# A change to a kernel

A Trainium2 kernel in raw Bass for eight cores. Each change is traced through the code before it is run; then its result is given, and at the end why.

## The inputs

From the reference program:

~~~python
D_MODEL = 2048
BATCH = 4
SEQ = 2048
DEPTH = 1
N_META = 16
D_MIX = D_MODEL
D_LRU = D_MIX // 2
D_CONF = D_MIX - D_LRU
LRU_HEADS = 16
LRU_HEAD_DIM = D_LRU // LRU_HEADS
LRU_CONV_WIDTH = 4
CONF_KERNEL = 31
LRU_C = 8.0
EPS = 1e-6
IN_COLS = 2 * D_LRU + 3 * D_CONF
def setup_inputs(seed: int = 0) -> dict:
    key = jax.random.key(seed)
    ks = jax.random.split(key, 24)
    f32 = jnp.float32
    n = lambda k, shape, s: jax.random.normal(k, shape, f32) * s
    x = n(ks[0], (BATCH, SEQ, D_MODEL), 1.0)
    meta_tokens = n(ks[1], (N_META, D_MODEL), 1.0)
    pre_norm_w = 1.0 + n(ks[2], (DEPTH, D_MODEL), 0.02)
    post_norm_w = 1.0 + n(ks[3], (DEPTH, D_MODEL), 0.02)
    w_in = n(ks[4], (DEPTH, D_MODEL, IN_COLS), D_MODEL ** -0.5)
    b_in = n(ks[5], (DEPTH, IN_COLS), 0.01)
    lru_conv_w = n(ks[6], (DEPTH, LRU_CONV_WIDTH, D_LRU), LRU_CONV_WIDTH ** -0.5)
    lru_conv_b = n(ks[7], (DEPTH, D_LRU), 0.01)
    w_gate_a = n(ks[8], (DEPTH, LRU_HEADS, LRU_HEAD_DIM, LRU_HEAD_DIM), LRU_HEAD_DIM ** -0.5)
    b_gate_a = n(ks[9], (DEPTH, D_LRU), 0.01)
    w_gate_x = n(ks[10], (DEPTH, LRU_HEADS, LRU_HEAD_DIM, LRU_HEAD_DIM), LRU_HEAD_DIM ** -0.5)
    b_gate_x = n(ks[11], (DEPTH, D_LRU), 0.01)
    a_c = jax.random.uniform(ks[12], (DEPTH, D_LRU), f32, 0.9, 0.999)
    a0 = a_c ** (1.0 / LRU_C)
    lru_lambda = jnp.log(a0) - jnp.log1p(-a0)
    conf_dw_w = n(ks[13], (DEPTH, CONF_KERNEL, D_CONF), CONF_KERNEL ** -0.5)
    conf_dw_b = n(ks[14], (DEPTH, D_CONF), 0.01)
    conf_ln_w = 1.0 + n(ks[15], (DEPTH, D_CONF), 0.02)
    conf_ln_b = n(ks[16], (DEPTH, D_CONF), 0.01)
    conf_pw_w = n(ks[17], (DEPTH, D_CONF, D_CONF), D_CONF ** -0.5)
    conf_pw_b = n(ks[18], (DEPTH, D_CONF), 0.01)
    w_out = n(ks[19], (DEPTH, D_MIX, D_MODEL), D_MIX ** -0.5)
    return {
        "x": x, "meta_tokens": meta_tokens,
        "pre_norm_w": pre_norm_w, "post_norm_w": post_norm_w,
        "w_in": w_in, "b_in": b_in,
        "lru_conv_w": lru_conv_w, "lru_conv_b": lru_conv_b,
        "w_gate_a": w_gate_a, "b_gate_a": b_gate_a,
        "w_gate_x": w_gate_x, "b_gate_x": b_gate_x,
        "lru_lambda": lru_lambda,
        "conf_dw_w": conf_dw_w, "conf_dw_b": conf_dw_b,
        "conf_ln_w": conf_ln_w, "conf_ln_b": conf_ln_b,
        "conf_pw_w": conf_pw_w, "conf_pw_b": conf_pw_b,
        "w_out": w_out,
    }
~~~

## The kernel

This version passes the check below. Parts that the changes do not touch are left out, as marked.

~~~python
import contextlib
import numpy as np
import concourse.bass as bass
import concourse.mybir as mybir
from concourse.bass_utils import run_bass_kernel_spmd
F32 = mybir.dt.float32
BF16 = mybir.dt.bfloat16
I32 = mybir.dt.int32
ALU = mybir.AluOpType
AF = mybir.ActivationFunctionType
AX = mybir.AxisListType
D = 2048
DC = 1024
# ... lines 14 to 16 left out
KT = 16
NWIN = 6
NQ = 8
PT = [(0, 348), (348, 346), (694, 346)]
OT = [(0, 512), (512, 512)]
GC_BANK = [0, 1, 2, 5]
# ... lines 23 to 42 stand in the diff
    return (1, h) if j == 2 else (j - 1, h)
def u_bank(j, h):
    if j < 2:
        return {(0, 0): 0, (1, 0): 2, (0, 1): 4, (1, 1): 0}[(j, h)]
    return 0 if h == 1 else 2
def chain_n(own, j, t):
    return 5 * j + (3 if own else 0) + t + 1
CHAIN = []
for _s in range(9):
    if _s > 0:
        CHAIN += [("cv", True, _s - 1, 0), ("cv", True, _s - 1, 1), ("r", True, _s - 1, 0), ("i", True, _s - 1, 0),
                  ("r", True, _s - 1, 1), ("i", True, _s - 1, 1)]
    if _s < 8:
        CHAIN += [("cv", False, _s, 0), ("cv", False, _s, 1), ("cv", False, _s, 2), ("r", False, _s, 0),
# ... lines 57 to 67 stand in the diff
    if n < 0:
        return {-3: (S.a_ub, u_n(7, 1)), -2: (S.v_v, u_n(7, 1)), -1: (S.a_ub, u_n(7, 0))}[n]
    j, i = n // 7, n % 7
    if i < 3:
        return S.v_xp, 3 * j + i + 1
    if i < 5:
        return S.a_g, 2 * j + i - 2
    return S.v_xo, 2 * j + i - 4
def win_q(kind, j):
    return {"ub": 2 * j, "ua": 2 * j + 1, "x": 16 + 2 * j, "g": 17 + 2 * j, "gc": 32 + j}[kind]
WIN_COL = ([c for j in range(8) for c in (24 + j, 16 + j)] + [c for j in range(8) for c in (j, 8 + j)]
           + list(range(32, 40)))
def win_free(S, q):
    if q < 16:
        return (S.t_ubh if q % 2 == 0 else S.t_uah), q // 2 + 1
    if q < 32:
        return (S.t_xo if q % 2 == 0 else S.t_g), 2 * ((q - 16) // 2) + 2
    return S.t_gc, 2 * (q - 32) + 2
def build_program():
    nc = bass.Bass("TRN2", target_bir_lowering=False)
    def din(name, shape):
        return nc.dram_tensor(name, list(shape), F32, kind="ExternalInput").ap()
# ... lines 90 to 94 left out
    pw_d = din("pw_w", (DC, DC))
# ... lines 96 to 101 left out
    out_d = nc.dram_tensor("out", [TO, D], F32, kind="ExternalOutput").ap()
    vd_d = nc.dram_tensor("vd", [DC, NQ, 132], BF16, kind="Internal").ap()
# ... lines 104 to 120 left out
    with stack:
        S = Sems()
# ... lines 123 to 128 left out
        def place(name, dims, dt, off=None):
            n = int(np.prod(dims)) * (2 if dt == BF16 else 4)
            if off is None:
                off = at[0]
                at[0] = off + (n + 31) // 32 * 32
            assert off % 4 == 0 and off + n <= SB_BYTES, (name, off, n)
            t = nc.alloc_sbuf_tensor_at(name, [128] + list(dims), dt, offset=base + off)
            return t.ap()
        vecs = place("vecs", (512,), F32)
        ident = place("ident", (128,), BF16)
        onesblk = place("onesblk", (128,), BF16)
        MU = place("mu", (128,), F32)
# ... lines 141 to 148 stand in the diff
        iota_g = place("iota_g", (128,), F32, cb0 + 1536)
        iota_h = place("iota_h", (128,), F32, cb0 + 2048)
        row1 = place("row1", (128,), F32, cb0 + 2560)
        wg0 = at[0]
        wga = place("wga", (8, 128), BF16)
# ... lines 154 to 159 left out
        HNT = place("hnt", (KT, TO), BF16)
        hntp0 = at[0]
        HNTP = place("hntp", (KT, TP), BF16)
        win0 = at[0]
        WIN = [place("win%d" % i, (KT, 128), BF16) for i in range(NWIN)]
# ... lines 165 to 177 left out
        XL = [place("xl%d" % i, (2080,), BF16) for i in range(2)]
# ... lines 179 to 196 left out
        PW = [place("pw%d" % i, (DC,), BF16, hntp0 + 16384 + i * 2048) for i in range(8)]
        ST = place("st", (8, NQ, 128), BF16, dg0)
        TT = [place("tt0", (NQ, 8, 16), BF16, dg0 + 16384), place("tt1", (NQ, 8, 16), BF16, to0 + 12288)]
        WHOME = ([wx0, cb0, dg40, dg40 + 4096, wg0]
                 + [win0 + (win_q("gc", m) % NWIN) * 4096 for m in range(2, 7)] + [cv0 + m * 4096 for m in range(6)])
        XE = [place("xe%d" % i, (D,), F32, hnt0 + i * 16384) for i in range(2)]
        OUTT = [place("outt%d" % i, (D,), F32, hnt0 + 8192 + i * 16384) for i in range(2)]
        NPOST = place("npost", (D,), F32, tp0)
        JK2 = place("jk2", (512,), BF16, to0 + 8192)
        WOUT = [place("wout%d" % i, (D,), BF16, WHOME[i]) for i in range(16)]
        PSB = [nc.alloc_psum_tensor("ps%d" % b, [128, 512], F32).ap() for b in range(8)]
        PST = [PSB[b].bitcast(BF16).rearrange("p (a b) -> p a b", a=8) for b in range(8)]
# ... lines 209 to 218 left out
        ORS = [vcol("osq", 7 * i + 6) for i in range(8)]
# ... lines 220 to 225 left out
        d_xe = [S.d_xe0, S.d_xe1]
        d_out = [S.d_out0, S.d_out1]
# ... lines 228 to 231 left out
        TB = 6
# ... lines 233 to 241 left out
        def _(e):
            def transposes(i):
# ... lines 244 to 246 left out
                else:
                    e.wait_ge(S.a_tr, i)
                    e.wait_ge(S.v_tr, i)
                n = rows(i)
                for k in range(KT):
                    ins = e.transpose(out=PST[TB + k // 8][:, k % 8, 0:n],
                                      in_=HNB[i % 3][0:n, k * 128:(k + 1) * 128], identity=ident[0:n, 0:n])
                ins.then_inc(S.t_tr, 1)
            def win_wait(q):
                e.wait_ge(d_win[q % NWIN], 16 * (q // NWIN + 1))
            def proj(q, out, rhs, k0=0, k1=KT):
                for k in range(k0, k1):
                    ins = e.matmul(out, lhsT=WIN[q % NWIN][:, k, :], rhs=rhs(k), start=(k == 0), stop=(k == KT - 1))
                return ins
            def glu_part(kind, j, i, n=1):
                e.wait_ge(S.a_tr, i + n)
                e.wait_ge(S.v_tr, i + n)
                h, o = i // 4, 128 * (i % 4)
                if i == 4 and j == 1:
                    e.wait_ge(S.a_ub if kind == "ub" else S.v_v, u_n(0, 0))
                q = win_q(kind, j)
                win_wait(q)
                ins = proj(q, PSB[u_bank(j, h) + (kind == "ua")][:, o:o + 128 * n],
                           lambda k: HNT[:, k, 128 * i:128 * (i + n)])
                if (i + n) % 4 == 0:
                    ins.then_inc(S.t_ub if kind == "ub" else S.t_ua, 1)
            def ub(j, h):
                e.wait_ge(S.a_ub, u_n(*u_before(j, h)))
                win_wait(win_q("ub", j))
                proj(win_q("ub", j), PSB[u_bank(j, h)], lambda k: HNT[:, k, 512 * h:512 * h + 512]).then_inc(S.t_ub, 1)
            def ua(j, h):
                e.wait_ge(S.v_v, u_n(*u_before(j, h)))
                win_wait(win_q("ua", j))
                proj(win_q("ua", j), PSB[u_bank(j, h) + 1], lambda k: HNT[:, k, 512 * h:512 * h + 512]).then_inc(S.t_ua, 1)
            def halo(j):
                e.wait_ge(S.a_tr, 9)
                e.wait_ge(S.v_tr, 9)
                if j > 0:
                    e.wait_ge(S.a_ubh, j)
                else:
                    e.wait_ge(S.a_ub, u_n(0, 1))
                proj(win_q("ub", j), PSB[4][:, 0:32], lambda k: HNTP[:, k, 1008:1040]).then_inc(S.t_ubh, 1)
                if j > 0:
                    e.wait_ge(S.v_vh, j)
                else:
                    e.wait_ge(S.v_v, u_n(0, 1))
                proj(win_q("ua", j), PSB[5][:, 0:32], lambda k: HNTP[:, k, 1008:1040]).then_inc(S.t_uah, 1)
            e.wait_ge(S.d_npre, 16)
            e.wait_ge(S.v_row, 1)
            for b in range(4):
                e.matmul(PSB[b], lhsT=row1[0:1, :], rhs=NROW[0:1, 512 * b:512 * b + 512], start=True,
                         stop=True).then_inc(S.t_np, 1)
            transposes(0)
            glu_part("ub", 0, 0)
            glu_part("ua", 0, 0)
            transposes(1)
            glu_part("ub", 0, 1)
            glu_part("ua", 0, 1)
            glu_part("ub", 1, 0, 2)
            transposes(2)
            glu_part("ub", 0, 2)
            glu_part("ua", 0, 2)
            transposes(3)
            glu_part("ub", 1, 2)
            glu_part("ua", 1, 0, 3)
# ... lines 312 to 317 stand in the diff
            halo(0)
# ... lines 319 to 326 stand in the diff
                ua(j, 1)
                if T_AT[j][1] is not None:
                    transposes(T_AT[j][1])
                halo(j)
            def slot_bank(n):
                sem, v = slot_free(S, n - 3)
                e.wait_ge(sem, v)
                return PSB[n % 3]
            def xp(j, t, k0=0, k1=KT):
                c0, n = PT[t]
                g = 7 * j + t
                bank = slot_bank(g) if k0 == 0 else PSB[g % 3]
                win_wait(win_q("x", j))
                ins = proj(win_q("x", j), bank[:, 0:n], lambda k: HNTP[:, k, c0:c0 + n], k0, k1)
                if k1 == KT:
                    ins.then_inc(S.t_xp, 1)
            def gate_g(j, h):
                bank = slot_bank(7 * j + 3 + h)
                win_wait(win_q("g", j))
                proj(win_q("g", j), bank, lambda k: HNT[:, k, 512 * h:512 * h + 512]).then_inc(S.t_g, 1)
            def xo(j, h, k0, k1):
                g = 7 * j + 5 + h
                bank = slot_bank(g) if k0 == 0 else PSB[g % 3]
                ins = proj(win_q("x", j), bank, lambda k: HNT[:, k, 512 * h:512 * h + 512], k0, k1)
                if k1 == KT:
                    ins.then_inc(S.t_xo, 1)
            def conv4(own, j, t):
# ... lines 354 to 357 left out
                if own:
                    e.wait_ge(S.v_xo, 2 * j + 2)
# ... lines 360 to 363 left out
                b = PSB[chain_bank("cv", own, j, t)]
                for k in range(4):
                    ins = e.matmul(b[:, 0:n], lhsT=dg4[:, j * 4 + k, :], rhs=XL[j % 2][:, o + k:o + k + n],
                                   start=(k == 0), stop=(k == 3))
                ins.then_inc(S.t_cv, 1)
            def gates(own, j, t):
                t0, n = (OT if own else PT)[t]
                xcb = XCBO if own else XCBP
                e.wait_ge(S.p_xcb, chain_n(own, j, t))
                sem, v = chain_free(S, "r", own, j, t)
                e.wait_ge(sem, v)
                e.matmul(PSB[chain_bank("r", own, j, t)][:, 0:n], lhsT=wga[:, j, :], rhs=xcb[:, t0:t0 + n],
                         start=True, stop=True).then_inc(S.t_ga, 1)
                sem, v = chain_free(S, "i", own, j, t)
                e.wait_ge(sem, v)
                e.matmul(PSB[chain_bank("i", own, j, t)][:, 0:n], lhsT=wgx[:, j, :], rhs=xcb[:, t0:t0 + n],
                         start=True, stop=True).then_inc(S.t_gx, 1)
            def conv31(g4):
                e.wait_ge(d_dg[g4 % 2], 16 * (g4 // 2 + 1))
                e.wait_ge(d_vp[g4 // 4], 128)
                if g4 == 0:
                    e.wait_ge(S.v_vh, 8)
                else:
                    e.wait_ge(S.v_c, g4)
                for i in range(4):
                    for m in range(5):
                        ins = e.matmul(PSB[5][:, 128 * i:128 * i + 128],
                                       lhsT=DG[g4 % 2][:, 40 * i + 8 * m:40 * i + 8 * m + 8, :].rearrange("p a b -> p (a b)"),
# ... lines 392 to 405 stand in the diff
            e.wait_ge(S.v_tr, 17)
            e.wait_ge(S.d_dg4, 16)
            e.wait_ge(S.v_xlz, 2)
            e.wait_ge(S.d_wga, 16)
            e.wait_ge(S.d_wgx, 16)
# ... lines 411 to 434 left out
                xo(j, 1, 8, KT)
                gates(False, j, 2)
                stats(2 * j)
                conv31(2 * j + 1)
            def turn_tokens(a):
# ... lines 440 to 446 stand in the diff
                ins.then_inc(S.t_t1, 1)
            def turn_channels(a):
                e.wait_ge(S.v_t1, a + 1)
                if a == 0:
                    e.wait_ge(S.a_r, 40)
                    e.wait_ge(S.a_i, 40)
                if a >= 2:
                    e.wait_ge(S.v_t2, a - 1)
                for q in range(NQ):
                    ins = e.transpose(out=PST[3 + a % 2][:, q, :], in_=TT[a % 2][:, q, :, :].rearrange("n g c -> n (g c)"),
                                      identity=ident)
                ins.then_inc(S.t_t2, 1)
            for m in range(16):
# ... lines 460 to 463 left out
                elif m == 3:
                    e.wait_ge(S.v_c, 16)
                else:
                    e.wait_ge(S.a_gc, m - 3)
                win_wait(win_q("gc", j))
                proj(win_q("gc", j), PSB[GC_BANK[m % 4]], lambda k: HNT[:, k, 512 * h:512 * h + 512]).then_inc(S.t_gc, 1)
# ... lines 470 to 473 left out
                elif m == 1:
                    gates(True, 7, 0)
                elif m == 2:
# ... lines 477 to 482 left out
            e.wait_ge(S.v_t2, 8)
            for m in range(16):
                hh, co = m // 8, m % 8
                if 4 <= m < 8:
                    e.wait_ge(S.a_gc, 9 + m)
                elif m >= 8:
                    e.wait_ge(S.v_pw, m - 7)
                for ci in range(8):
                    ins = e.matmul(PSB[PW_BANK[m % 8]], lhsT=PW[ci][:, co * 128:(co + 1) * 128],
                                   rhs=ST[:, ci, 4 * hh:4 * hh + 4, :].rearrange("p a b -> p (a b)"), start=(ci == 0), stop=(ci == 7))
                ins.then_inc(S.t_pw, 1)
            e.wait_ge(S.v_yl, 8)
            e.wait_ge(S.v_pw, 16)
            def outproj(i, dsl, cc):
                y = YL if cc < 8 else YC
                return e.matmul(PSB[(i % 2) * 4 + dsl], lhsT=y[:, cc % 8, i * 128:(i + 1) * 128],
                                rhs=WOUT[cc][:, dsl * 512:(dsl + 1) * 512], start=(cc == 0), stop=(cc == 15))
            for cc in range(15):
                if cc % 4 == 0:
                    e.wait_ge(d_wout[cc // 4], 64)
                for dsl in range(4):
                    outproj(0, dsl, cc)
            for dsl in range(4):
                outproj(0, dsl, 15).then_inc(S.t_op, 1)
# ... lines 507 to 513 stand in the diff
        @block.scalar
        def _(e):
            def squares(i):
                e.wait_ge(d_x[i % 4], 16 * (i // 4 + 1))
                if i > 0:
                    e.wait_ge(S.a_sq, i)
                n = rows(i)
                e.activation(out=JK[0:n, :], in_=XS[i % 4][0:n, :], func=AF.Square, accum_out=SQ[i]).then_inc(S.a_sq, 1)
            def root(i):
                e.wait_ge(S.v_sd, i + 1)
                e.activation(out=SD[i], in_=SD[i], func=AF.Sqrt).then_inc(S.a_sd, 1)
            def copy_t(i):
                e.wait_ge(S.t_tr, i + 1)
                dst, n = tr_dst(i, 0)
                e.activation(out=dst, in_=PST[TB][:, :, 0:n], func=AF.Copy).then_inc(S.a_tr, 1)
            def sigmoid_b(j, h):
                e.wait_ge(S.t_ub, u_n(j, h))
                if j >= 2:
                    e.wait_ge(S.v_v, u_n(j - 2, h))
                e.activation(out=SG[j % 2][:, 32 + 512 * h:544 + 512 * h], in_=PSB[u_bank(j, h)], func=AF.Sigmoid,
                             bias=vcol("b_in", 24 + j)).then_inc(S.a_ub, 1)
            def sigmoid_h(j):
                e.wait_ge(S.t_ubh, j + 1)
                if j >= 2:
                    e.wait_ge(S.v_vh, j - 1)
                e.activation(out=SG[j % 2][:, 0:32], in_=PSB[4][:, 0:32], func=AF.Sigmoid,
                             bias=vcol("b_in", 24 + j)).then_inc(S.a_ubh, 1)
            e.wait_ge(S.v_one, 1)
# ... lines 542 to 547 left out
                root(i)
            sigmoid_b(0, 0)
            sigmoid_b(1, 0)
            for i in range(6, 9):
                squares(i)
                copy_t(i - 1)
# ... lines 554 to 559 stand in the diff
            sigmoid_h(0)
# ... lines 561 to 567 stand in the diff
            copy_t(9)
            sigmoid_h(2)
            root(11)
            root(12)
            for j in (3, 4):
                sigmoid_b(j, 0)
                squares(13 + 2 * (j - 3))
                sigmoid_b(j, 1)
# ... lines 576 to 581 left out
            sigmoid_b(5, 0)
            sigmoid_b(5, 1)
# ... lines 584 to 586 left out
            sigmoid_b(6, 0)
            sigmoid_b(6, 1)
            copy_t(16)
            sigmoid_h(6)
            sigmoid_b(7, 0)
            sigmoid_b(7, 1)
            sigmoid_h(7)
            e.activation(out=vcol("tmp", 0, 8), in_=vcol("lam", 0, 8), func=AF.Exp, scale=-1.0).then_inc(S.a_lam, 1)
            e.wait_ge(S.a_lam, 1)
            e.activation(out=vcol("tmp", 0, 8), in_=vcol("tmp", 0, 8), func=AF.Ln, bias=vcol("one")).then_inc(S.a_lam, 1)
            def gate_r(own, j, t):
# ... lines 598 to 603 left out
                e.wait_ge(S.t_ga, chain_n(own, j, t))
                e.activation(out=(RO if own else RP)[:, t0:t0 + n], in_=PSB[chain_bank("r", own, j, t)][:, 0:n],
                             func=AF.Tanh, bias=vcol("hga", j), scale=0.5).then_inc(S.a_r, 1)
            def gate_i(own, j, t):
# ... lines 608 to 610 left out
                e.wait_ge(S.t_gx, chain_n(own, j, t))
                e.activation(out=(IO if own else IP)[:, t0:t0 + n], in_=PSB[chain_bank("i", own, j, t)][:, 0:n],
                             func=AF.Tanh, bias=vcol("hgx", j), scale=0.5).then_inc(S.a_i, 1)
            def decay(own, j):
# ... lines 615 to 617 left out
                e.wait_ge(S.a_r, last)
                e.activation(out=x, in_=r, func=AF.Exp, scale=vcol("cexp", j), bias=vcol("cexp", j)).then_inc(S.a_m2, 1)
                e.activation(out=r, in_=r, func=AF.Exp, scale=vcol("ch", j), bias=vcol("ch", j)).then_inc(S.a_a, 1)
            def mult(own, j):
                x = XO if own else XP
                e.wait_ge(S.a_m2, 2 * j + (2 if own else 1))
                e.activation(out=x, in_=x, func=AF.Sqrt, bias=vcol("qtr"), scale=-0.25).then_inc(S.a_m, 1)
            def silu_g(j, h):
                e.wait_ge(S.t_g, 2 * j + h + 1)
                e.activation(out=YL[:, j, 512 * h:512 * h + 512], in_=PSB[(7 * j + 3 + h) % 3], func=AF.Silu,
                             bias=vcol("b_in", 8 + j)).then_inc(S.a_g, 1)
            def casts(g4):
                e.wait_ge(S.v_c, g4 + 1)
# ... lines 631 to 638 stand in the diff
                if j > 0:
                    casts(2 * j - 1)
                    decay(False, j - 1)
                    gate_r(True, j - 1, 0)
                    gate_i(True, j - 1, 0)
                    gate_r(True, j - 1, 1)
# ... lines 645 to 647 left out
                if j > 0:
                    mult(False, j - 1)
                    mult(True, j - 1)
# ... lines 651 to 658 left out
            def silu_gc(m):
                j, h = m // 2, m % 2
                e.wait_ge(S.t_gc, m + 1)
                e.activation(out=YC[:, j, 512 * h:512 * h + 512], in_=PSB[GC_BANK[m % 4]], func=AF.Silu,
                             bias=vcol("b_in", 32 + j)).then_inc(S.a_gc, 1)
# ... lines 664 to 670 left out
            e.wait_ge(S.v_var, 1)
            e.activation(out=MSQ, in_=MSQ, func=AF.Ln, bias=vcol("eps")).then_inc(S.a_ln, 1)
            e.wait_ge(S.a_ln, 1)
            e.activation(out=RSTD, in_=MSQ, func=AF.Exp, scale=-0.5).then_inc(S.a_rstd, 1)
            def silu_s(a):
                e.wait_ge(S.v_cn, a + 1)
                for g in range(8 * a, 8 * a + 8):
                    e.activation(out=SP_[:, g, :], in_=C[:, g, :], func=AF.Silu, bias=vcol("lnbP", g),
                                 scale=vcol("lnwP", g)).then_inc(S.a_s, 1)
# ... lines 680 to 686 left out
            mult(False, 7)
            mult(True, 7)
            for m in range(12, 16):
                silu_gc(m)
            for i in range(8):
                for dsl in range(4):
                    e.wait_ge(S.t_op, 4 * i + dsl + 1)
                    if i == 0 and dsl == 0:
                        e.wait_ge(S.v_yl, 8)
                    else:
                        e.wait_ge(S.a_osq, 4 * i + dsl)
                    e.activation(out=JK2, in_=PSB[(i % 2) * 4 + dsl], func=AF.Square,
                                 accum_out=OSQ[i][:, dsl:dsl + 1]).then_inc(S.a_osq, 1)
                e.wait_ge(S.v_sd2, i + 1)
                e.activation(out=OSD[i], in_=OSD[i], func=AF.Sqrt).then_inc(S.a_sd2, 1)
        @block.vector
        def _(e):
            e.memset(row1, 1.0).then_inc(S.v_row, 1)
            e.memset(vcol("one"), 1.0).then_inc(S.v_one, 1)
            e.wait_ge(S.p_iota, 1)
# ... lines 707 to 709 left out
            e.wait_ge(S.p_iota, 2)
# ... lines 711 to 714 left out
            e.scalar_tensor_tensor(out=onesblk, in0=iota_g, scalar=0.5, in1=iota_h, op0=ALU.is_lt,
                                   op1=ALU.mult).then_inc(S.v_set, 1)
# ... lines 717 to 719 left out
            e.wait_ge(S.d_vecs, 16)
            e.tensor_scalar(out=vcol("hga", 0, 8), in0=vcol("bga", 0, 8), scalar1=0.5, scalar2=None,
                            op0=ALU.mult).then_inc(S.v_set, 1)
            e.tensor_scalar(out=vcol("hgx", 0, 8), in0=vcol("bgx", 0, 8), scalar1=0.5, scalar2=None,
                            op0=ALU.mult).then_inc(S.v_set, 1)
            def prep(i):
                e.wait_ge(S.a_sq, i + 1)
                e.tensor_scalar(out=SD[i], in0=SQ[i], scalar1=1.0 / D, scalar2=EPS, op0=ALU.mult,
                                op1=ALU.add).then_inc(S.v_sd, 1)
            def scale(i):
                n = rows(i)
                e.wait_ge(S.a_sd, i + 1)
                e.reciprocal(out=RS[i], in_=SD[i]).then_inc(S.v_rs, 1)
                if i >= 3:
                    e.wait_ge(S.t_tr, i - 2)
                e.wait_ge(S.v_rs, i + 1)
                e.scalar_tensor_tensor(out=HNB[i % 3][0:n, :], in0=XS[i % 4][0:n, :], scalar=RS[i], in1=NPRE[0:n, :],
                                       op0=ALU.mult, op1=ALU.mult).then_inc(S.v_hb, 1)
            def copy_t(i):
                e.wait_ge(S.t_tr, i + 1)
                dst, n = tr_dst(i, 8)
                e.tensor_copy(out=dst, in_=PST[TB + 1][:, :, 0:n]).then_inc(S.v_tr, 1)
            def glu(j, h):
                e.wait_ge(S.t_ua, u_n(j, h))
                e.wait_ge(S.a_ub, u_n(j, h))
                if j >= 3:
                    e.wait_ge(d_vd[j % 3], 16 * (j // 3))
                e.scalar_tensor_tensor(out=V[j % 3][:, 4 * h:4 * h + 4, 4:132],
                                       in0=PSB[u_bank(j, h) + 1].rearrange("p (q n) -> p q n", q=4),
                                       scalar=vcol("b_in", 16 + j),
                                       in1=SG[j % 2][:, 32 + 512 * h:544 + 512 * h].rearrange("p (q n) -> p q n", q=4),
                                       op0=ALU.add, op1=ALU.mult).then_inc(S.v_v, 1)
            def glu_h(j):
                e.wait_ge(S.t_uah, j + 1)
                e.wait_ge(S.a_ubh, j + 1)
                if j >= 3:
                    e.wait_ge(d_vd[j % 3], 16 * (j // 3))
                e.scalar_tensor_tensor(out=V[j % 3][:, :, 0:4], in0=PSB[5][:, 0:32].rearrange("p (n q) -> p q n", q=8),
                                       scalar=vcol("b_in", 16 + j),
                                       in1=SG[j % 2][:, 0:32].rearrange("p (n q) -> p q n", q=8),
                                       op0=ALU.add, op1=ALU.mult).then_inc(S.v_vh, 1)
                e.wait_ge(S.v_vh, j + 1)
                e.tensor_scalar(out=V[j % 3][:, :, 0:2], in0=V[j % 3][:, :, 0:2], scalar1=vcol("flag"), scalar2=None,
                                op0=ALU.mult).then_inc(S.v_vfix, 1)
            for b in range(4):
                e.wait_ge(S.t_np, b + 1)
                e.tensor_copy(out=NPRE[:, 512 * b:512 * b + 512], in_=PSB[b]).then_inc(S.v_np, 1)
            e.wait_ge(S.v_np, 4)
# ... lines 768 to 771 left out
                copy_t(i - 1)
                scale(i)
            glu(0, 0)
            glu(1, 0)
            for i in range(6, 9):
# ... lines 777 to 782 stand in the diff
            e.wait_ge(S.d_flag, 16)
            glu_h(0)
            glu_h(1)
            prep(9)
# ... lines 787 to 793 stand in the diff
            glu(2, 1)
            glu_h(2)
            scale(11)
            scale(12)
            for j in (3, 4):
                i = 13 + 2 * (j - 3)
                glu(j, 0)
                prep(i)
                copy_t(10 + 2 * (j - 3))
                glu(j, 1)
# ... lines 804 to 808 left out
            glu(5, 0)
            copy_t(14)
            glu(5, 1)
            copy_t(15)
            glu_h(5)
            glu(6, 0)
            copy_t(16)
            glu(6, 1)
            glu_h(6)
            e.memset(XL[0][:, 0:4], 0.0).then_inc(S.v_xlz, 1)
            e.memset(XL[1][:, 0:4], 0.0).then_inc(S.v_xlz, 1)
            glu(7, 0)
            glu(7, 1)
            glu_h(7)
            e.wait_ge(S.a_lam, 2)
            e.tensor_scalar(out=vcol("cexp", 0, 8), in0=vcol("tmp", 0, 8), scalar1=-8.0, scalar2=None,
                            op0=ALU.mult).then_inc(S.v_set, 1)
            e.tensor_scalar(out=vcol("ch", 0, 8), in0=vcol("tmp", 0, 8), scalar1=-4.0, scalar2=None,
                            op0=ALU.mult).then_inc(S.v_set, 1)
            def evac_xp(j, t):
                c0, n = PT[t]
                e.wait_ge(S.t_xp, 3 * j + t + 1)
                if j >= 2 and t == 0:
                    e.wait_ge(S.t_cv, chain_n(True, j - 2, 1))
                e.tensor_scalar(out=XL[j % 2][:, 3 + c0:3 + c0 + n], in0=PSB[(7 * j + t) % 3][:, 0:n],
                                scalar1=vcol("b_in", j), scalar2=None, op0=ALU.add).then_inc(S.v_xp, 1)
                if t == 2:
                    e.wait_ge(S.v_xp, 3 * j + t + 1)
                    e.tensor_scalar(out=XL[j % 2][:, 1024:1027], in0=XL[j % 2][:, 1024:1027], scalar1=vcol("flag"),
                                    scalar2=None, op0=ALU.mult).then_inc(S.v_xfix, 1)
            def evac_xo(j, h):
                e.wait_ge(S.t_xo, 2 * j + h + 1)
                nat = XL[j % 2][:, 3 + TP:3 + TP + TO].rearrange("p (n q) -> p n q", q=NQ)
                e.tensor_scalar(out=nat[:, :, 4 * h:4 * h + 4],
                                in0=PSB[(7 * j + 5 + h) % 3].rearrange("p (q n) -> p n q", q=4),
                                scalar1=vcol("b_in", j), scalar2=None, op0=ALU.add).then_inc(S.v_xo, 1)
            def evac_xc(own, j, t):
                t0, n = (OT if own else PT)[t]
                e.wait_ge(S.t_cv, chain_n(own, j, t))
# ... lines 848 to 851 left out
                e.tensor_scalar(out=(XO if own else XP)[:, t0:t0 + n], in0=PSB[chain_bank("cv", own, j, t)][:, 0:n],
                                scalar1=vcol("lcb", j), scalar2=None, op0=ALU.add).then_inc(S.v_xc, 1)
            def gate_in(own, j, t):
                t0, n = (OT if own else PT)[t]
                e.wait_ge(S.a_i, chain_n(own, j, t))
                e.wait_ge(S.v_xc, chain_n(own, j, t))
                i, x = (IO, XO) if own else (IP, XP)
                e.scalar_tensor_tensor(out=i[:, t0:t0 + n], in0=i[:, t0:t0 + n], scalar=1.0, in1=x[:, t0:t0 + n],
                                       op0=ALU.add, op1=ALU.mult).then_inc(S.v_i, 1)
# ... lines 861 to 865 left out
            def scan_p(j):
                e.wait_ge(S.v_u, 2 * j + 1)
                e.wait_ge(S.a_a, 2 * j + 1)
                e.tensor_tensor_scan(out=IP[:, 0:1024], data0=RP[:, 0:1024], data1=IP[:, 0:1024], initial=0.0,
                                     op0=ALU.mult, op1=ALU.add).then_inc(S.v_hin, 1)
                e.wait_ge(S.v_hin, 3 * j + 1)
                e.tensor_scalar(out=vcol("hin", j), in0=IP[:, 1023:1024], scalar1=vcol("flag"), scalar2=None,
                                op0=ALU.mult).then_inc(S.v_hin, 1)
                e.wait_ge(S.v_hin, 3 * j + 2)
                e.tensor_tensor_scan(out=IP[:, 1024:TP], data0=RP[:, 1024:TP], data1=IP[:, 1024:TP],
                                     initial=vcol("hin", j), op0=ALU.mult, op1=ALU.add).then_inc(S.v_hin, 1)
                e.wait_ge(S.v_hin, 3 * j + 3)
                e.tensor_copy(out=vcol("hst", j), in_=IP[:, TP - 1:TP]).then_inc(S.v_hst, 1)
            def scan_o(j):
                e.wait_ge(S.v_u, 2 * j + 2)
                e.wait_ge(S.a_a, 2 * j + 2)
                e.wait_ge(S.v_hst, j + 1)
                e.tensor_tensor_scan(out=IO, data0=RO, data1=IO, initial=vcol("hst", j), op0=ALU.mult,
                                     op1=ALU.add).then_inc(S.v_scan, 1)
            def y_lru(j):
                e.wait_ge(S.v_scan, j + 1)
                e.wait_ge(S.a_g, 2 * j + 2)
                y = YL[:, j, :].rearrange("p (q n) -> p q n", q=NQ)
                e.tensor_tensor(out=y, in0=IO.rearrange("p (n q) -> p q n", q=NQ), in1=y, op=ALU.mult).then_inc(S.v_yl, 1)
            def evac_c(g4):
                e.wait_ge(S.t_c31, g4 + 1)
                if g4 == 0:
                    e.wait_ge(S.d_vd0, 48)
                    e.wait_ge(S.d_vd1, 48)
                    e.wait_ge(S.d_vd2, 32)
                e.tensor_tensor(out=C[:, 4 * g4:4 * g4 + 4, :], in0=PSB[5].rearrange("p (a b) -> p a b", a=4),
                                in1=vcol("cdbP", 4 * g4, 4).unsqueeze(2).broadcast_to([128, 4, 128]),
                                op=ALU.add).then_inc(S.v_c, 1)
# ... lines 899 to 930 left out
            evac_c(15)
            evac_xc(True, 7, 0)
            evac_xc(True, 7, 1)
            e.wait_ge(S.t_sq, 16)
            e.tensor_scalar(out=MU, in0=PSB[6][:, 0:128], scalar1=1.0 / DC, scalar2=None, op0=ALU.mult).then_inc(S.v_mu, 1)
# ... lines 936 to 942 stand in the diff
                    e.wait_ge(S.a_c2, 16)
                cc = C[:, 8 * a:8 * a + 8, :]
                e.tensor_tensor(out=cc, in0=cc, in1=MU.unsqueeze(1).broadcast_to([128, 8, 128]),
                                op=ALU.subtract).then_inc(S.v_sub, 1)
            def norm(a):
                e.wait_ge(S.a_rstd, 1)
                e.wait_ge(S.v_sub, a + 1)
                cc = C[:, 8 * a:8 * a + 8, :]
                e.tensor_tensor(out=cc, in0=cc, in1=RSTD.unsqueeze(1).broadcast_to([128, 8, 128]),
                                op=ALU.mult).then_inc(S.v_cn, 1)
# ... lines 953 to 963 left out
            def evac_t1(a):
                e.wait_ge(S.t_t1, a + 1)
                if a >= 2:
                    e.wait_ge(S.t_t2, a - 1)
                e.tensor_copy(out=TT[a % 2].rearrange("n q g c -> n g q c"),
                              in_=PST[6 + a % 2].rearrange("n g (q c) -> n g q c", q=NQ)).then_inc(S.v_t1, 1)
            def evac_t2(a):
                e.wait_ge(S.t_t2, a + 1)
                e.tensor_copy(out=ST[:, a, :, :], in_=PST[3 + a % 2]).then_inc(S.v_t2, 1)
# ... lines 973 to 981 left out
            y_lru(7)
            for m in range(16):
                hh, co = m // 8, m % 8
                e.wait_ge(S.t_pw, m + 1)
                e.wait_ge(S.a_gc, 16)
# ... lines 987 to 1003 stand in the diff
                e.tensor_scalar(out=OSD[i], in0=OTOT[i], scalar1=1.0 / D, scalar2=EPS, op0=ALU.mult,
                                op1=ALU.add).then_inc(S.v_sd2, 1)
# ... lines 1006 to 1021 stand in the diff
                if q >= NWIN:
                    sem, v = win_free(S, q - NWIN)
                    e.wait_ge(sem, v)
                e.dma_start(out=WIN[q % NWIN], in_=win_d[WIN_COL[q]]).then_inc(d_win[q % NWIN], 16)
            def load_wout(cc):
                e.dma_start(out=WOUT[cc], in_=wout_d[cc * 128:(cc + 1) * 128, :]).then_inc(d_wout[cc // 4], 16)
            def cast_xc(own, j, t):
                t0, n = (OT if own else PT)[t]
                e.wait_ge(S.v_xc, chain_n(own, j, t))
                e.tensor_copy(out=(XCBO if own else XCBP)[:, t0:t0 + n],
                              in_=(XO if own else XP)[:, t0:t0 + n]).then_inc(S.p_xcb, 1)
            def taps(g4):
                if g4 >= 2:
                    e.wait_ge(S.t_c31, g4 - 1)
                e.dma_start(out=DG[g4 % 2], in_=taps_d[g4].rearrange("p (a b) -> p a b", b=16)).then_inc(d_dg[g4 % 2], 16)
            e.iota(iota_i, pattern=[[1, 128]], base=0, channel_multiplier=-1).then_inc(S.p_iota, 1)
            e.iota(iota_b, pattern=[[16, 8], [0, 16]], base=0, channel_multiplier=-1).then_inc(S.p_iota, 1)
            e.wait_ge(S.d_vecs, 16)
            load_win(0)
            e.wait_ge(S.d_x0, 16)
# ... lines 1042 to 1047 left out
            e.dma_start(out=wga, in_=wga_d).then_inc(S.d_wga, 16)
            e.dma_start(out=wgx, in_=wgx_d).then_inc(S.d_wgx, 16)
            e.dma_start(out=dg4, in_=dg4_d).then_inc(S.d_dg4, 16)
# ... lines 1051 to 1053 left out
            e.wait_ge(S.a_sq, 17)
# ... lines 1055 to 1074 left out
            e.wait_ge(S.t_xp, 24)
# ... lines 1076 to 1081 left out
            e.wait_ge(S.t_sq, 16)
            load_wout(1)
            e.wait_ge(S.t_cv, 40)
            load_wout(2)
            load_wout(3)
            e.wait_ge(S.t_gx, 40)
            load_wout(4)
            e.wait_ge(S.t_gc, 6)
            load_wout(5)
            for m in range(4):
                e.wait_ge(S.t_gc, 2 * (3 + m) + 2)
                load_wout(6 + m)
                if m < 3:
# ... lines 1095 to 1107 stand in the diff
                if i >= 4:
                    e.wait_ge(S.a_sq, i - 3)
                    e.wait_ge(S.v_hb, i - 3)
                if 2 <= i < 8:
                    e.wait_ge(d_x[(i - 2) % 4], 16 * ((i - 2) // 4 + 1))
                e.dma_start(out=XS[i % 4][0:rows(i), :], in_=x_src(i)).then_inc(d_x[i % 4], 16)
            def ship_v(j):
                e.wait_ge(S.v_v, u_n(j, 1))
                e.wait_ge(S.v_vfix, j + 1)
                e.dma_start(out=vd_d[128 * j:128 * j + 128], in_=V[j % 3]).then_inc(d_vd[j % 3], 16)
            def fetch_v(pair):
                for j in (2 * pair, 2 * pair + 1):
                    e.wait_ge(d_vd[j % 3], 16 * (j // 3 + 1))
                for q in range(NQ):
                    e.dma_start(out=VP[16 * q:16 * q + 16, 16 * pair:16 * pair + 16, :],
                                in_=vd_q[q, :, 16 * pair:16 * pair + 16, :]).then_inc(d_vp[pair], 16)
            e.dma_start(out=vecs[:, 0:NVEC], in_=vec_d[:, 0:NVEC]).then_inc(S.d_vecs, 16)
            e.dma_start(out=NROW[0:1, :], in_=npre_d).then_inc(S.d_npre, 16)
            load_x(0)
            load_x(1)
            e.dma_start(out=vcol("flag"), in_=flag_d).then_inc(S.d_flag, 16)
            for i in range(2, 13):
                load_x(i)
            ship_v(0)
# ... lines 1132 to 1141 stand in the diff
            ship_v(5)
            fetch_v(2)
            ship_v(6)
            ship_v(7)
            fetch_v(3)
            e.wait_ge(S.d_wout3, 64)
            e.wait_ge(S.v_hst, 8)
            e.dma_start(out=NPOST, in_=npost_d).then_inc(S.d_npost, 16)
            e.wait_ge(S.t_gc, 16)
            for i in range(2):
                e.dma_start(out=XE[i], in_=xo_q[i]).then_inc(d_xe[i], 16)
# ... lines 1153 to 1162 stand in the diff
            e.wait_ge(S.d_out0, 256)
            e.wait_ge(S.d_out1, 256)
    return nc
_CACHE = {}
def _layout(inp):
    f = np.float32
# ... lines 1169 to 1217 left out
    for core in range(8):
# ... lines 1219 to 1238 left out
    for core in range(8):
# ... lines 1240 to 1242 left out
~~~

## The check

Each version is built for the chip and then run in the instruction-level simulator with its race detector on. The run must end, and the outputs must be finite and agree with the reference within bounds. A version can fail by a data race, a semaphore race, a deadlock, NaN or inf, wrong values, a read of memory that it has not written, or a refusal by the build. The simulator fills memory that was never written with NaN and refuses most reads of bytes that still belong to an earlier tile.

## Change 1, to the kernel above

~~~diff
--- before.py
+++ after.py
@@ -23,20 +23,20 @@
 PW_BANK = [3, 4, 6, 7, 0, 1, 2, 5]
 NT = 17
 SEMS = (
-    "t_t1 t_t2 v_t1 v_t2 v_one d_vd2 v_xo d_dg4 d_wout0 d_wout1 d_wout2 d_wout3 d_dg0 d_dg1 t_np v_np v_row d_x0 d_x1 d_x2 d_x3 d_vecs d_flag d_npre d_wga d_wgx "
+    "v_on t_t1 t_t2 v_t1 v_t2 v_one d_vd2 v_xo d_dg4 d_wout0 d_wout1 d_wout2 d_wout3 d_dg0 d_dg1 t_np v_np v_row d_x0 d_x1 d_x2 d_x3 d_vecs d_flag d_npre d_wga d_wgx "
     "d_win0 d_win1 d_win2 d_win3 d_win4 d_win5 d_pw d_npost d_xe0 d_xe1 d_out0 d_out1 "
     "d_vd0 d_vd1 d_vp0 d_vp1 d_vp2 d_vp3 "
-    "p_iota p_xcb p_res "
+    "p_iota p_xcb "
     "v_set v_sd v_rs v_hb v_tr v_v v_vh v_vfix v_xp v_xfix v_xc v_i v_u v_hin v_hst v_scan v_yl v_c "
-    "v_mu v_msq v_var v_sub v_cn v_pw v_tot v_sd2 v_rs2 v_ot v_res v_xlz "
-    "a_lam a_sq a_sd a_tr a_ub a_ubh a_r a_i a_m2 a_a a_m a_g a_gc a_cb a_c2 a_ln a_rstd a_s "
+    "v_mu v_msq v_var v_sub v_cn v_pw v_tot v_sd2 v_rs2 v_res v_xlz "
+    "a_lam a_sq a_sd a_tr a_ub a_ubh a_r a_i a_m2 a_a a_m a_g a_gc a_c2 a_ln a_rstd a_s "
     "a_osq a_sd2 "
-    "t_tr t_ub t_ua t_ubh t_uah t_xp t_xo t_g t_gc t_cv t_ga t_gx t_c31 t_mean t_sq t_pw t_op"
+    "t_tr t_ub t_ua t_ubh t_uah t_xp t_xo t_g t_gc t_cv t_ga t_gx t_c31 t_sq t_pw t_op"
 ).split()
 class Sems:
     pass
 def u_n(j, h):
-    return {(0, 0): 1, (1, 0): 2, (0, 1): 3, (1, 1): 4}[(j, h)] if j < 2 else 2 * j + h + 1
+    return {(0, 0): 1, (1, 0): 2, (2, 0): 3, (0, 1): 4, (1, 1): 5}.get((j, h), 2 * j + h + 1)
 def u_before(j, h):
     if j < 2:
         return (0, 0) if (j, h) == (1, 1) else None
@@ -57,11 +57,11 @@
                   ("i", False, _s, 0), ("r", False, _s, 1), ("i", False, _s, 1), ("r", False, _s, 2),
                   ("i", False, _s, 2)]
 def chain_bank(kind, own, j, t):
-    return 3 + CHAIN.index((kind, own, j, t)) % 2
+    return (3, 4, 7)[CHAIN.index((kind, own, j, t)) % 3]
 def chain_free(S, kind, own, j, t):
-    m = CHAIN.index((kind, own, j, t)) - 2
+    m = CHAIN.index((kind, own, j, t)) - 3
     if m < 0:
-        return (S.v_v, u_n(7, 0)) if m == -2 else (S.a_ubh, 8)
+        return {-3: (S.v_v, u_n(7, 0)), -2: (S.a_ubh, 8), -1: (S.v_tr, 17)}[m]
     k2, o2, j2, t2 = CHAIN[m]
     return {"cv": S.v_xc, "r": S.a_r, "i": S.a_i}[k2], chain_n(o2, j2, t2)
 def slot_free(S, n):
@@ -141,8 +141,7 @@
         MSQ = place("msq", (128,), F32)
         RSTD = place("rstd", (128,), F32)
         cb0 = at[0]
-        CB = [place("cb%d" % i, (512,), BF16) for i in range(2)]
-        C2B = [place("c2b%d" % i, (512,), BF16) for i in range(2)]
+        CCB = [place("ccb%d" % i, (2, 512), BF16) for i in range(2)]
         iota_i = place("iota_i", (128,), I32, cb0)
         iota_b = place("iota_b", (128,), I32, cb0 + 512)
         iota_f = place("iota_f", (128,), F32, cb0 + 1024)
@@ -312,6 +311,10 @@
             for i in range(3, 8):
                 glu_part("ub", 0, i)
                 glu_part("ua", 0, i)
+                if i == 5:
+                    ub(2, 0)
+                elif i == 6:
+                    ua(2, 0)
                 transposes(i + 1)
                 glu_part("ub", 1, i)
                 glu_part("ua", 1, i)
@@ -319,8 +322,9 @@
             halo(1)
             T_AT = {2: (9, None), 3: (10, 11), 4: (12, 13), 5: (14, 15), 6: (16, None), 7: (None, None)}
             for j in range(2, 8):
-                ub(j, 0)
-                ua(j, 0)
+                if j > 2:
+                    ub(j, 0)
+                    ua(j, 0)
                 ub(j, 1)
                 if T_AT[j][0] is not None:
                     transposes(T_AT[j][0])
@@ -392,14 +396,10 @@
                                        rhs=VP[:, 4 * g4 + i, 4 - m:132 - m], start=(m == 0), stop=(m == 4))
                 ins.then_inc(S.t_c31, 1)
             def stats(g4):
-                e.wait_ge(S.a_cb, g4 + 1)
-                for i in range(4):
-                    ins = e.matmul(PSB[6][:, 0:128], lhsT=onesblk, rhs=CB[g4 % 2][:, 128 * i:128 * i + 128],
-                                   start=(g4 == 0 and i == 0), stop=(g4 == 15 and i == 3))
-                ins.then_inc(S.t_mean, 1)
                 e.wait_ge(S.a_c2, g4 + 1)
                 for i in range(4):
-                    ins = e.matmul(PSB[7][:, 0:128], lhsT=onesblk, rhs=C2B[g4 % 2][:, 128 * i:128 * i + 128],
+                    ins = e.matmul(PSB[6][:, 0:256].rearrange("p (a b) -> p a b", a=2), lhsT=onesblk,
+                                   rhs=CCB[g4 % 2][:, :, 128 * i:128 * i + 128],
                                    start=(g4 == 0 and i == 0), stop=(g4 == 15 and i == 3))
                 ins.then_inc(S.t_sq, 1)
             e.wait_ge(S.a_tr, 17)
@@ -440,7 +440,10 @@
                 e.wait_ge(S.a_s, 8 * a + 8)
                 if a == 0:
                     e.wait_ge(S.v_var, 1)
-                if a >= 2:
+                elif a == 1:
+                    e.wait_ge(S.a_r, 40)
+                    e.wait_ge(S.a_i, 40)
+                else:
                     e.wait_ge(S.v_t1, a - 1)
                 for g in range(8):
                     ins = e.transpose(out=PST[6 + a % 2][:, g, :], in_=SP_[:, 8 * a + g, :], identity=ident)
@@ -507,7 +510,8 @@
             for i in range(1, 8):
                 for dsl in range(4):
                     if i >= 2:
-                        e.wait_ge(S.v_ot, 4 * (i - 2) + dsl + 1)
+                        e.wait_ge(S.v_on, 4 * (i - 2) + dsl + 1)
+                        e.wait_ge(S.a_osq, 4 * (i - 2) + dsl + 1)
                     for cc in range(15):
                         outproj(i, dsl, cc)
                     outproj(i, dsl, 15).then_inc(S.t_op, 1)
@@ -554,6 +558,7 @@
                 root(i)
             squares(9)
             squares(10)
+            sigmoid_b(2, 0)
             sigmoid_b(0, 1)
             sigmoid_b(1, 1)
             copy_t(8)
@@ -561,7 +566,6 @@
             sigmoid_h(1)
             root(9)
             root(10)
-            sigmoid_b(2, 0)
             squares(11)
             squares(12)
             sigmoid_b(2, 1)
@@ -631,8 +635,9 @@
                 if g4 >= 2:
                     e.wait_ge(S.t_sq, g4 - 1)
                 src = C[:, 4 * g4:4 * g4 + 4, :]
-                e.activation(out=CB[g4 % 2].rearrange("p (a b) -> p a b", a=4), in_=src, func=AF.Copy).then_inc(S.a_cb, 1)
-                e.activation(out=C2B[g4 % 2].rearrange("p (a b) -> p a b", a=4), in_=src, func=AF.Square).then_inc(S.a_c2, 1)
+                e.activation(out=CCB[g4 % 2][:, 0, :].rearrange("p (a b) -> p a b", a=4), in_=src, func=AF.Copy)
+                e.activation(out=CCB[g4 % 2][:, 1, :].rearrange("p (a b) -> p a b", a=4), in_=src,
+                             func=AF.Square).then_inc(S.a_c2, 1)
             e.wait_ge(S.v_set, 12)
             e.wait_ge(S.v_hb, 17)
             for j in range(8):
@@ -777,6 +782,7 @@
                 prep(i)
                 copy_t(i - 1)
                 scale(i)
+            glu(2, 0)
             glu(0, 1)
             glu(1, 1)
             copy_t(8)
@@ -787,7 +793,6 @@
             prep(10)
             scale(9)
             scale(10)
-            glu(2, 0)
             prep(11)
             prep(12)
             copy_t(9)
@@ -936,7 +941,7 @@
             e.wait_ge(S.v_mu, 1)
             e.tensor_tensor(out=MSQ, in0=MU, in1=MU, op=ALU.mult).then_inc(S.v_msq, 1)
             e.wait_ge(S.v_msq, 1)
-            e.scalar_tensor_tensor(out=MSQ, in0=PSB[7][:, 0:128], scalar=1.0 / DC, in1=MSQ, op0=ALU.mult,
+            e.scalar_tensor_tensor(out=MSQ, in0=PSB[6][:, 128:256], scalar=1.0 / DC, in1=MSQ, op0=ALU.mult,
                                    op1=ALU.subtract).then_inc(S.v_var, 1)
             def centre(a):
                 if a == 0:
@@ -987,17 +992,23 @@
                 y = YC[:, co, 512 * hh:512 * hh + 512]
                 e.scalar_tensor_tensor(out=y, in0=PSB[PW_BANK[m % 8]], scalar=vcol("pwb", co), in1=y, op0=ALU.add,
                                        op1=ALU.mult).then_inc(S.v_pw, 1)
-            def out_slice(i, dsl):
+            def weigh(i, dsl):
                 sl = slice(512 * dsl, 512 * dsl + 512)
-                e.scalar_tensor_tensor(out=OUTT[i % 2][:, sl], in0=PSB[(i % 2) * 4 + dsl], scalar=ORS[i],
-                                       in1=NPOST[:, sl], op0=ALU.mult, op1=ALU.mult).then_inc(S.v_ot, 1)
-            def add_slice(i, dsl):
+                e.wait_ge(S.t_op, 4 * i + dsl + 1)
+                if i == 0 and dsl == 0:
+                    e.wait_ge(S.d_npost, 16)
+                if i >= 2 and dsl == 0:
+                    e.wait_ge(d_out[i % 2], 64 * (i // 2))
+                e.tensor_tensor(out=OUTT[i % 2][:, sl], in0=PSB[(i % 2) * 4 + dsl], in1=NPOST[:, sl],
+                                op=ALU.mult).then_inc(S.v_on, 1)
+            def finish(i, dsl):
                 sl = slice(512 * dsl, 512 * dsl + 512)
-                e.wait_ge(S.v_ot, 4 * i + dsl + 1)
-                e.wait_ge(d_xe[i % 2], 16 * (i // 2 + 1))
-                e.tensor_tensor(out=OUTT[i % 2][:, sl], in0=OUTT[i % 2][:, sl], in1=XE[i % 2][:, sl],
-                                op=ALU.add).then_inc(S.v_res, 1)
+                e.wait_ge(S.v_on, 4 * i + dsl + 1)
+                e.scalar_tensor_tensor(out=OUTT[i % 2][:, sl], in0=OUTT[i % 2][:, sl], scalar=ORS[i],
+                                       in1=XE[i % 2][:, sl], op0=ALU.mult, op1=ALU.add).then_inc(S.v_res, 1)
             for i in range(8):
+                for dsl in range(4):
+                    weigh(i, dsl)
                 e.wait_ge(S.a_osq, 4 * i + 4)
                 e.tensor_reduce(out=OTOT[i], in_=OSQ[i], axis=AX.X, op=ALU.add).then_inc(S.v_tot, 1)
                 e.wait_ge(S.v_tot, i + 1)
@@ -1006,16 +1017,9 @@
                 e.wait_ge(S.a_sd2, i + 1)
                 e.reciprocal(out=ORS[i], in_=OSD[i]).then_inc(S.v_rs2, 1)
                 e.wait_ge(S.v_rs2, i + 1)
-                if i == 0:
-                    e.wait_ge(S.d_npost, 16)
-                if i >= 2:
-                    e.wait_ge(d_out[i % 2], 64 * (i // 2))
-                out_slice(i, 0)
-                out_slice(i, 1)
-                add_slice(i, 1)
-                out_slice(i, 2)
-                out_slice(i, 3)
-                add_slice(i, 3)
+                e.wait_ge(d_xe[i % 2], 16 * (i // 2 + 1))
+                for dsl in range(4):
+                    finish(i, dsl)
         @block.gpsimd
         def _(e):
             def load_win(q):
@@ -1095,13 +1099,6 @@
                     e.wait_ge(S.t_t1, 2 * m + 2)
                     load_wout(10 + 2 * m)
                     load_wout(11 + 2 * m)
-            for i in range(8):
-                for dsl in (0, 2):
-                    sl = slice(512 * dsl, 512 * dsl + 512)
-                    e.wait_ge(S.v_ot, 4 * i + dsl + 1)
-                    e.wait_ge(d_xe[i % 2], 16 * (i // 2 + 1))
-                    e.tensor_tensor(out=OUTT[i % 2][:, sl], in0=OUTT[i % 2][:, sl], in1=XE[i % 2][:, sl],
-                                    op=ALU.add).then_inc(S.p_res, 1)
         @block.sync
         def _(e):
             def load_x(i):
@@ -1132,10 +1129,10 @@
             ship_v(1)
             load_x(13)
             load_x(14)
-            fetch_v(0)
             load_x(15)
             ship_v(2)
             load_x(16)
+            fetch_v(0)
             ship_v(3)
             fetch_v(1)
             ship_v(4)
@@ -1153,10 +1150,7 @@
             for i in range(8):
                 for dsl in range(4):
                     sl = slice(512 * dsl, 512 * dsl + 512)
-                    if dsl % 2 == 0:
-                        e.wait_ge(S.p_res, 2 * i + dsl // 2 + 1)
-                    else:
-                        e.wait_ge(S.v_res, 2 * i + dsl // 2 + 1)
+                    e.wait_ge(S.v_res, 4 * i + dsl + 1)
                     e.dma_start(out=out_q[i, :, sl], in_=OUTT[i % 2][:, sl]).then_inc(d_out[i % 2], 16)
                 if i < 6:
                     e.dma_start(out=XE[i % 2], in_=xo_q[i + 2]).then_inc(d_xe[i % 2], 16)
~~~

### Trace

1. The diff in order.
 - SEMS: adds `v_on`; drops `p_res`, `v_ot`, `a_cb`, `t_mean`.
 - `u_n`: unit (2,0) becomes third.
 - `chain_bank`/`chain_free`: three banks (3, 4, 7), distance 3.
 - CB and C2B merge into `CCB`.
 - PE: `ub(2,0)` and `ua(2,0)` move into the i=5 and i=6 trips.
 - `stats`: one matmul into bank 6, columns 0:256.
 - `turn_tokens(1)`: new waits on `a_r` and `a_i`.
 - outproj: waits on `v_on` and `a_osq`.
 - ScalarE and VectorE: `sigmoid_b(2,0)` and `glu(2,0)` move earlier.
 - `casts`: the first copy has no increment.
 - MSQ reads `PSB[6][:, 128:256]`.
 - Tail: `weigh`/`finish` replace `out_slice`/`add_slice`; the gpsimd adds are gone.
 - sync: `fetch_v(0)` comes after `load_x(16)`; the stores wait on `v_res`.

2. Does `u_n` match the three queues? The map gives (0,0)=1, (1,0)=2, (2,0)=3, (0,1)=4, (1,1)=5; then (2,1)=6, (3,0)=7, (7,1)=16. On PE, `t_ub` becomes 1 and 2 in trip i=3, 3 from `ub(2,0)` at i=5, and 4 and 5 at i=7. `t_ua` becomes 3 at i=6. ScalarE runs (0,0), (1,0), (2,0), (0,1), (1,1), and VectorE runs the same order. The counts agree.

3. Banks of the moved unit. `u_bank(2,0)` is 2, and ua goes to 3. `ub` waits for `a_ub` at u_n(1,0)=2 and `ua` for `v_v` at 2, which are the last readers of banks 2 and 3. The rhs `HNT[:, k, 0:512]` needs tiles 0 to 3; `glu_part("ub", 0, 5)` has already waited for `a_tr` at 6. Windows 4 and 5 are below NWIN, so their loads have no free-wait; their place among the hidden gpsimd lines is not shown.

4. Can that move deadlock? `ub(2,0)` needs `sigmoid_b(1,0)`, which needs `t_ub` 2 from trip i=3. `ua(2,0)` needs `glu(1,0)`, issued before VectorE's 6..8 loop. `sigmoid_b(2,0)` follows `copy_t(7)`, and its `t_ub` 3 comes from i=5. SG[0] columns 32:544 wait for `v_v` 1, which is `glu(0,0)`. `halo(0)` waits for u_n(0,1)=4 on both semaphores, the readers of banks 4 and 5. `ub(3,0)` waits for 3, `ub(3,1)` for 6. No cycle appears in the printed lines.

5. The chain. CHAIN holds 9 + 7·15 + 6 = 120 entries. Index 0 is bank 3 and waits for `v_v` 15, `glu(7,0)` reading bank 3. Index 1 is bank 4 with `a_ubh` 8. Index 2 is bank 7 with `v_tr` 17, the last read of PST[7]. Index 3, `r(False,0,0)`, waits for `v_xc` 1, the reader of index 0. A middle entry n waits for the reader of n-3 on the same bank. Index 119 is `i(True,7,1)` in bank 7. Part of PE's call order is left out (411 to 434); the printed calls agree with the list.

6. Does bank 7 pass cleanly to the transposes? `turn_tokens(1)` writes PST[7] after `a_r` and `a_i` reach 40, which covers indices 116 and 119. `turn_tokens(0)` writes PST[6] after `v_var`, which follows `v_mu`, so both statistics reads of bank 6 are over. `gates(True, 7, 0)` sits at m == 1; the exact place of `turn_tokens(1)` is hidden. The pw matmuls into banks 3, 4, 6 and 7 wait for `v_t2` 8.

7. Stats. Output and rhs are both [128, 2, 128], 256 fp32 columns in one bank. One group exists, `start` only at g4=0, i=0, so no second first-matmul clears it. CCB takes 2 × 2048 B, as did CB plus C2B, so later offsets hold and `load_wout(1)` at cb0 still waits for `t_sq` 16.

8. `casts` gives the plain copy no increment, and PE waits only for `a_c2`. Is the copy's half covered? The two writes go to different halves, the Square follows on the same engine, and the Trainium skill's PSUM page calls ScalarE's queue strict FIFO with updates fired on instruction completion. That supports it, though the skill does not state in so many words that a later ScalarE increment covers an earlier write. A residual doubt remains.

9. sync order. `load_x(15)` needs `a_sq` and `v_hb` at 12, both met before the j=3 loops. `ship_v(2)` needs `v_v` 6 and `v_vfix` 3, which come from `glu(2,1)` and `glu_h(2)`. `load_x(16)` needs 13. `fetch_v(0)` still precedes `ship_v(3)`, so `d_vd0` at 16 has one meaning there.

10. Tail semaphores. `weigh(2,0)` waits for `d_out0` at 64, the four stores of i=0. `finish` waits for `v_on` 4i+dsl+1, `v_rs2` and `d_xe`. Stores wait for `v_res` 4i+dsl+1, ending at 32. XE[i%2] reloads after `v_res` 4i+4, so its readers are done. The final 256 is 4·4·16. The algebra (acc·npost)·ors + x is unchanged apart from rounding order.

11. Tail banks. At i=0, dsl=0, PE raises `t_op` to 1. VectorE's `weigh` waits only on `S.t_op, 4 * i + dsl + 1` (plus `d_npost`) and reads `PSB[(i % 2) * 4 + dsl]`, bank 0. ScalarE waits on the same `t_op` value (plus `v_yl` 8, already met) and reads the same bank 0 for its Square. Is either held for the other? Before the change `out_slice` came after `e.wait_ge(S.a_osq, 4 * i + 4)`, so ScalarE had finished. Now that wait stands after all four `weigh` calls, and ScalarE has no wait on `v_on`. Neither precedes the other.

12. Is read against read harmless? The Trainium skill's PSUM page says no: VectorE and ScalarE reads of one bank and quadrant at once raise PSUM_COLLISION, reads against reads included, and colliding reads return wrong data. Both operands span all 128 partitions and the same 512 columns, so every quadrant is shared. At a middle trip, i=3, dsl=2, both go for bank 6 on `t_op` 15; at i=7, dsl=3, both go for bank 7 on `t_op` 32. The new PE wait on `a_osq` orders only the next write after both reads; it puts nothing between them.

13. Elsewhere the printed code keeps the two engines apart: PST[6] against PST[7], `u_bank` against `u_bank + 1`, halo bank 4 against 5. The tail is the one printed place where they share a bank unordered.

14. Weighing. The renumbering, the chain, the merged statistics and the tail counts close on printed waits. What stays open is the unordered ScalarE and VectorE read pair in all 32 output slices, with the uncounted copy of step 8 a lesser doubt. A detector that looks only at pairs with a write would let the read pair through, which leaves a fair chance of passing. The forecast is a PSUM bank conflict between `weigh` and ScalarE's Square, first at i=0, dsl=0.

Verdict before the run: it fails with a data race (chance of passing: 42 in 100).

### Result

The version failed with a data race.

~~~text
PsumBankConflict: PSUM bank conflict (core 0): DVE READ(ps0) and the earlier Activation READ(ps0) both use PSUM bank 0, partitions 0-31, and nothing orders them: the earlier instruction is Activation instruction #337 and engine DVE is only synchronized with Activation instructions through #336.
Prior Instruction I-5462 : ACT Activation out=[dt.bfloat16@jk2_116_set:[[512, 128], [1, 512]], dt.float32@vecs_43_set+386:[[512, 128], [1, 1]]] in=[dt.float32@ps0_set:[[512, 128], [1, 512]], 0, 1, 0] func=ActivationFunctionType.Square  update:S[s_a_osq]++1
Current Instruction I-6514 : DVE TensorTensor out=[dt.float32@outt0_113_set:[[2048, 128], [1, 512]]] in=[dt.float32@ps0_set:[[512, 128], [1, 512]], dt.float32@npost_115_set:[[2048, 128], [1, 512]]] op=AluOpType.mult  update:S[s_v_on]++1
~~~

## Trying a fix

Steps 11 and 12 found it: `weigh(0, 0)` (DVE TensorTensor, update s_v_on) and the Square (Activation #337, update s_a_osq) both read ps0, while DVE is synchronized only through #336. A wait in `weigh` on that slice's own `a_osq` count supplies the order for all 32 slices.

~~~diff
--- before.py
+++ after.py
@@ -996,4 +996,5 @@
                 sl = slice(512 * dsl, 512 * dsl + 512)
                 e.wait_ge(S.t_op, 4 * i + dsl + 1)
+                e.wait_ge(S.a_osq, 4 * i + dsl + 1)
                 if i == 0 and dsl == 0:
                     e.wait_ge(S.d_npost, 16)
~~~

Square number 4i+dsl+1 raises `a_osq` to exactly that count, so each `weigh` follows its Square. No cycle arises: within trip i the Squares need only `t_op` and earlier ScalarE work, and the wait on `v_sd2` stands after all four. PE still waits for both readers, and the `d_out` and `v_res` totals stay. A second fault hidden later in the tail is the remaining risk, and it looks small. Chance of passing: 90 in 100.

The patched version passed the check.

The run confirms that the added wait closes the reported pair and that the tail ends with right values; the patched version was not run on a chip. It cures the fault. It gives up the overlap of each `weigh` with its own Square; the new PE wait on `a_osq` becomes redundant. The forecast's "need only `t_op`" is false for the first Square, which also waits for `v_yl` 8, raised before any `weigh`.

## Why change 1 failed

The deciding rule is the message's own, and the Trainium skill's PSUM page states it too: two engines may not use one bank and quadrant at once, reads against reads included. Before the change `out_slice` ran after `a_osq` had reached 4·i + 4, so all four Squares had finished. A chip could be harmed wherever the two reads overlap: that page measured PSUM_COLLISION, with wrong data for colliding readers.

The trace in hindsight. Steps 11 and 12 decided it and hold: bank 6 on `t_op` 15, bank 7 on 32, 32 slices. The chain's 120 entries, `u_n` and `d_out` 256 also recount correctly. Step 14's doubt, "A detector that looks only at pairs with a write", is settled: the message reports two READs. Steps 3, 5 and 6 met left-out lines and said so. Step 8's uncounted copy also stands in the patched version, so the checker accepts it; the chip is not settled by that.

To carry over. When a PSUM read on one engine is moved ahead of its wait on another engine's read of the same bank and quadrant, check that a semaphore still orders the two reads; a common wait on the matmul does not.
